# A change to a kernel

A Trainium2 kernel in raw Bass. Each change is traced through the code before it is run; then its result is given, and at the end why.

## The inputs

From the reference program:

~~~python
D_MODEL = 1024
BATCH = 1
SEQ = 1024
DEPTH = 2
DEC_BATCH = 8
DEC_SEQ = 4
PAST_LEN = 8192
PAGE_SIZE = 128
N_EVEN = (DEPTH + 1) // 2
N_ODD = DEPTH // 2
EPS = 1e-6
A_CH = 256
A_CONV = 31
B_HEAD_DIM = 64
B_HPG = 4
B_WINDOWS = (128, 512, 2048)
B_DILATIONS = (1, 4, 16)
B_GROUPS = 3
B_HEADS = B_GROUPS * B_HPG
B_SUB_WINDOW = 128
B_BLOCK = 128
N_BUCKETS = 32
MAX_DISTANCE = 2048
C_CH = 512
C_CONV = 3
D_CH = 512
D_GROUPS = 4
D_GROUP_CH = D_CH // D_GROUPS
D_CHUNK = 128
FFN_HIDDEN = -(-8 * D_MODEL // (3 * 256)) * 256
E_IN = 2 * A_CH + 3 * B_HEADS * B_HEAD_DIM
E_OUT_IN = A_CH + B_HPG * B_HEAD_DIM
O_IN = 3 * C_CH + 2 * D_CH
O_OUT_IN = C_CH + D_CH
kernel_name = "hybrid_confconv_dilattn_shortconv_gmlp_step"
~~~

The reference program's inputs, by name, type and shape:

~~~text
x_prompt: float32 [1, 1024, 1024]
x_sample: float32 [8, 4, 1024]
c_prompt: float32 [1, 1024]
c_sample: float32 [8, 1024]
state_a_conv: float32 [1, 8, 30, 256]
cache_b_kv0: float32 [1, 8, 128, 2, 4, 64]
cache_b_kv1: float32 [1, 8, 512, 2, 4, 64]
cache_b_kv2: float32 [1, 8, 2048, 2, 4, 64]
state_c_conv: float32 [1, 8, 2, 512]
rel_bias_table: float32 [32, 12]
ada_w: float32 [2, 1024, 6144]
ada_b: float32 [2, 6144]
norm_mix_g: float32 [2, 1024]
norm_ffn_g: float32 [2, 1024]
ffn_w_gate_up: float32 [2, 1024, 5632]
ffn_w_down: float32 [2, 2816, 1024]
final_norm_g: float32 [1024]
e_w_in: float32 [1, 1024, 2816]
a_conv_w: float32 [1, 31, 256]
a_conv_b: float32 [1, 256]
a_ln_g: float32 [1, 256]
a_ln_b: float32 [1, 256]
e_w_out: float32 [1, 512, 1024]
o_w_in: float32 [1, 1024, 2560]
c_conv_w: float32 [1, 3, 512]
c_conv_b: float32 [1, 512]
d_ln_g: float32 [1, 512]
d_ln_b: float32 [1, 512]
d_spatial_w: float32 [1, 4, 128, 128]
d_spatial_b: float32 [1, 4, 128]
o_w_out: float32 [1, 1024, 1024]
~~~

## The kernel

This version passes the check below. Parts that the changes do not touch are left out, as marked.

~~~python
from contextlib import ExitStack
from dataclasses import dataclass
import numpy as np
import concourse.bass as bass
from concourse import mybir
F32 = mybir.dt.float32
F32R = mybir.dt.float32r
ALU = mybir.AluOpType
ACT = mybir.ActivationFunctionType
AX_X = mybir.AxisListType.X
P = 128
D_MODEL = 1024
KT = D_MODEL // P
SEQ = 1024
NB, NS = 8, 4
S_TOK = NB * NS
TOK = SEQ + S_TOK
BLK = TOK // 3
# ... lines 19 to 21 left out
HPG, DH = 4, 64
# ... lines 23 to 27 left out
EPS = 1e-6
# ... lines 29 to 33 left out
V_ADA, V_MIX, V_FFN, V_FIN, V_AW, V_AB, V_ALG, V_ALB, V_CW, V_CB, V_DLG, V_DLB, V_ALL = (
# ... lines 35 to 41 left out
def shape_constants():
    ident = np.eye(P, dtype=np.float32)
# ... lines 44 to 64 left out
    own = (col_b[None] == row_b[:, None]) & (col_s[None] == row_s[:, None])
# ... lines 66 to 74 left out
    return {"other_step": other_step, "select": select, "ident": ident, "rel_prompt": prompt, "rel_sample": onehot, "mask_sample": mask, "row_step": steps,
            "pair_sum": np.tile(np.eye(S_TOK, 9, dtype=np.float32), (4, 1))}
# ... lines 77 to 131 left out
def make_plan():
# ... lines 133 to 148 left out
        items.append(Item(kind, weights=weights, col=col, unit=take("unit"),
                          big=take("big", 2 if kind == "project" else 8), **kw))
    def pieces(weights, col, **kw):
        made = []
# ... lines 153 to 160 left out
    def one(kind, count=0, **kw):
# ... lines 162 to 261 left out
    def down_pieces(weights, col, **kw):
        made = []
# ... lines 264 to 329 left out
def build_trunk(nc: bass.Bass, A: dict, O: dict):
# ... lines 331 to 341 left out
    R_MH, R_ML = region(4 * TILE4), region(4 * TILE4)
    R_W = region((NRAW + 2) * 8192)
    R_V = region(8192)
    R_T = region(KT * TILE4 // 2)
    def at(name, off, shape, dt=F32):
        return nc.alloc_sbuf_tensor_at(name, shape, dt, offset=off)[:]
    small = [top[0]]
    def keep(name, shape, dt=F32):
        size = (int(np.prod(shape[1:])) * 4 + 31) // 32 * 32
        small[0] += size
        return at(name, small[0] - size, shape, dt)
    x = at("x", R_X, [P, KT, TOK])
    h_hi = at("h_hi", R_HH, [P, KT, TOK], F32R)
    h_lo = at("h_lo", R_HL, [P, KT, TOK], F32R)
    mid_hi = at("mid_hi", R_MH, [P, 2, 2, TOK], F32R)
    mid_lo = at("mid_lo", R_ML, [P, 2, 2, TOK], F32R)
    w_raw = [at(f"w_raw{s}", R_W + 8192 * s, [P, 2048]) for s in range(NRAW)]
    w_lo = [at(f"w_lo{s}", R_W + 8192 * s, [P, 2048], F32R) for s in range(NRAW)]
    w_hi = [at(f"w_hi{s}", R_W + 8192 * (NRAW + s), [P, 2048], F32R) for s in range(2)]
    tmp = at("tmp", R_T, [P, 4, TOK])
# ... lines 362 to 369 stand in the diff
    mod = keep("mod", [P, 12, KT, 9])
    acc_s = keep("acc_s", [P, KT, S_TOK])
    new_qk = keep("new_qk", [P, 512])
# ... lines 373 to 410 left out
    bias = at("bias", R_T + 10624, [P, HPG, 256])
# ... lines 412 to 425 left out
    q_own = at("q_own", R_HL + 16896, [P, 4, 769])
    q_rows = at("q_rows", R_HL + 30496, [P, 6, 2, 4, 4])
# ... lines 428 to 433 stand in the diff
    ln_t = at("ln_t", R_ML, [P, 2, TOK])
    ws_raw = at("ws_raw", R_ML + 2 * TILE4, [P, 4, P])
# ... lines 436 to 440 left out
    nt = at("nt", R_MH, [P, KT, TOK])
# ... lines 442 to 446 left out
    d_o = nc.dram_tensor("scratch_o", (3, SEQ, 264), F32, kind="Internal").ap()
    d_kv = nc.dram_tensor("scratch_kv", (3, S_TOK, 512), F32, kind="Internal").ap()
    with ExitStack() as ctx:
# ... lines 450 to 461 left out
        def misc(q):
            return ps[:, misc_banks[misc_place[q][0]], :]
        def left(q):
            return misc_free[misc_place[q][0]]
        def sem(name):
            return ctx.enter_context(nc.semaphore(name))
        in_loaded, x_loaded, tabs_loaded = sem("in_loaded"), sem("x_loaded"), sem("tabs_loaded")
        raw_loaded = [sem(f"raw_loaded{s}") for s in range(NRAW)]
        w_hi_done, w_lo_done = sem("w_hi_done"), sem("w_lo_done")
        big_ready, misc_ready = sem("big_ready"), sem("misc_ready")
        big_free = [sem(f"big_free{s}") for s in range(2)]
        misc_free = [sem(f"misc_free{s}") for s in range(5)]
        dve_link, pool_link = sem("dve_link"), sem("pool_link")
        c_silu, consts_made, tab_made = sem("c_silu"), sem("consts_made"), sem("tab_made")
# ... lines 476 to 483 stand in the diff
        h_pool, h_dve = sem("h_pool"), sem("h_dve")
        ln_rs = sem("ln_rs")
        ln_sum, ln_sq, ln_sqsum, ln_scaled, ln_out = (
            sem("ln_sum"), sem("ln_sq"), sem("ln_sqsum"), sem("ln_scaled"), sem("ln_out"))
        mixed_hi, mixed_ready = sem("mixed_hi"), sem("mixed_ready")
        hid_hi, hid_lo = sem("hid_hi"), sem("hid_lo")
        st_packed, c_packed = sem("st_packed"), sem("c_packed")
        conv_step, st_stored = sem("conv_step"), sem("st_stored")
        bias_loaded, bias_fixed, k_stored, kv_stored = (
            sem("bias_loaded"), sem("bias_fixed"), sem("k_stored"), sem("kv_stored"))
        qk_half, sc_max, exp_done = sem("qk_half"), sem("sc_max"), sem("exp_done")
        o_stored = [sem(f"o_stored{s}") for s in range(4)]
        smp_loaded, sel_loaded, qw_zero, qw_made = sem("smp_loaded"), sem("sel_loaded"), sem("qw_zero"), sem("qw_made")
        cache_loaded = [sem(f"cache_loaded{s}") for s in range(3)]
        new_half, s_qked = sem("new_half"), sem("s_qked")
        s_max, s_exp, s_norm, v_used = sem("s_max"), sem("s_exp"), sem("s_norm"), sem("v_used")
        nat_loaded = [sem(f"nat_loaded{g}") for g in range(3)]
        comb_m, comb_e, comb_done = sem("comb_m"), sem("comb_e"), sem("comb_done")
        c_loaded, cpad_made, cst_stored, cconv_done = sem("c_loaded"), sem("cpad_made"), sem("cst_stored"), sem("cconv_done")
        d_loaded, wsT_made, wsS_loaded, vd_stored, yd_made = (
            sem("d_loaded"), sem("wsT_made"), sem("wsS_loaded"), sem("vd_stored"), sem("yd_made"))
        y_scaled, y_stored, caches_moved = sem("y_scaled"), sem("y_stored"), sem("caches_moved")
        def big_evacuated(e, t):
            e.wait_ge(big_free[t % 2], t // 2 + 1)
        def misc_evacuated(e, q):
            e.wait_ge(left(q), misc_place[q][1] + 1)
# ... lines 510 to 517 left out
        for it in dense_items:
# ... lines 519 to 524 left out
        ORDER = (2, 0, 1)
        TURN_OF_TILE = {n: 0 if n >= 6 else 1 if n < 2 else 2 for n in range(9)}
        OUT_ORDER = (6, 7, 8, 0, 1, 2, 3, 4, 5)
        def cols(turn):
            b = ORDER[turn]
# ... lines 530 to 541 stand in the diff
        x_tiles = [it.x for it in plan if it.kind == "x_in"]
        use_at = {(it.of or it).unit: i for i, it in enumerate(plan) if (it.of or it).unit is not None}
# ... lines 544 to 550 left out
        for i, it in enumerate(plan):
# ... lines 552 to 592 left out
        def _(sp):
# ... lines 594 to 620 left out
            def load_cache(c):
# ... lines 622 to 632 left out
                rows = [A[f"cache_b_kv{g}"][0, b, :, kv].rearrange("w h e -> w (h e)") for g in range(3)]
# ... lines 634 to 637 left out
            def store_tokens(g):
                made = [tokens_misc["tokens_v", g, 6], tokens_misc["tokens_v", g, 7], tokens_misc["tokens_new", g, 0]]
# ... lines 640 to 642 left out
                for kv, src in ((0, k_rows), (1, v_toks[g % 2])):
                    if g == 0:
                        sp.dma_start(dst[:, kv, :], src[:, 0 if kv == 0 else 7, :]).then_inc(k_stored, 16)
                    elif g == 1:
                        rows = src[:, 0:4, :] if kv == 0 else src[:, 1:8:2, :]
# ... lines 648 to 718 left out
        def _(act):
            def split_hi(u):
                r = raw_of[u]
                act.wait_ge(raw_loaded[r.slot], 16 * r.turn)
                if u >= 2:
                    act.wait_ge(*unit_end[u - 2])
                act.activation(w_hi[u % 2], w_raw[r.slot], ACT.Copy).then_inc(w_hi_done, 1)
            def evacuate(t, func, dst, **kw):
                act.wait_ge(big_ready, t + 1)
                return act.activation(blocks(dst), big(t)[:, :, 0:BLK], func, **kw).then_inc(big_free[t % 2], 1)
            def square0(k):
                if k >= 3:
                    act.wait_ge(sq0_summed, k - 2)
                dst = tmp[:, 2, 0:SEQ] if k == 0 else tmp[:, 3, 0:SEQ] if k % 2 else sq_first[:, 0:SEQ]
                act.activation(dst, x[:, k, 0:SEQ], ACT.Square).then_inc(sq0_made, 1)
# ... lines 734 to 742 stand in the diff
                    act.wait_ge(xn_made, 24 * n + 8 * turn + k + 1)
                    if turn == 0 and k == 0:
                        act.wait_ge(scales_made, n + 1)
                    shift, src, dst = mod[:, c, k, 0:1], nt[:, k, cols(turn)], h_hi[:, k, cols(turn)]
                    if k in LO_DVE:
                        act.activation(dst, src, ACT.Identity, bias=shift).then_inc(nhi_act, 1)
                    else:
                        act.activation(src, src, ACT.Identity, bias=shift).then_inc(aff_made, 1)
# ... lines 751 to 760 stand in the diff
            def exponents(g, i):
                step, nk = 16 * g + i, P * key_tiles(g, i // 2)
                act.wait_ge(sc_max, step + 1)
                for h in range(2):
                    o = o_rows[:, step % 4, :]
                    last = act.activation(sc[:, i % 2, h * nk:h * nk + nk], sc[:, i % 2, h * nk:h * nk + nk],
                                          ACT.Exp, bias=o[:, 130 + h:131 + h], accum_out=o[:, 128 + h:129 + h])
                last.then_inc(exp_done, 1)
            def leave(it, m):
# ... lines 770 to 776 left out
                elif it.role == "f_up":
                    big_evacuated(act, t)
                    act.activation(mid_hi[:, it.j % 2, m, :], tmp[:, m, :], ACT.Copy).then_inc(hid_hi, 1)
# ... lines 780 to 807 left out
            for it in plan:
# ... lines 809 to 813 left out
                elif it.kind == "ada":
# ... lines 815 to 819 left out
                    act.activation(ada_rows[rows_at(it.k)], misc(it.misc)[:, 0:256], ACT.Copy)\
                        .then_inc(left(it.misc), 1)
                elif it.kind == "x_in":
                    if it.k % 2:
                        act.wait_ge(big_ready, it.x + 1)
                        act.activation(x[:, it.k, 0:SEQ].rearrange("p (b n) -> p b n", b=2), big(it.x)[:, 0:2, :], ACT.Copy)
                        act.activation(x[:, it.k, SEQ:TOK], big(it.x)[:, 2, 0:S_TOK], ACT.Copy)\
                            .then_inc(big_free[it.x % 2], 1)
# ... lines 828 to 865 stand in the diff
                            act.wait_ge(big_ready, t + 1)
                            act.activation(y_rows[0:rows, m, :].rearrange("p (b n) -> p b n", b=2), big(t)[0:rows, 0:2, :],
                                           ACT.Copy).then_inc(big_free[t % 2], 1)
                elif it.kind == "project":
                    if it.first is None and it.unit + 1 in unit_end:
                        split_hi(it.unit + 1)
# ... lines 872 to 910 left out
                elif it.kind == "attend_store":
# ... lines 912 to 914 left out
                    rows = d_o[g][:, 132 * a:132 * a + 132]
# ... lines 916 to 938 left out
                elif it.kind == "ln_var":
# ... lines 940 to 944 left out
                    for m in range(it.nt):
                        act.wait_ge(ln_scaled, 2 if it.which == "a" else first + m + 1)
                        G, B = (V_ALG, V_ALB) if it.which == "a" else (V_DLG, V_DLB)
                        if it.which == "a":
                            act.activation(s if m == 0 else q, v[:, m, :], ACT.Silu, bias=vecs[:, B + m:B + m + 1],
                                           scale=vecs[:, G + m:G + m + 1]).then_inc(ln_out, 1)
                        else:
                            act.activation(v[:, m, :], v[:, m, :], ACT.Identity, bias=vecs[:, B + m:B + m + 1],
                                           scale=vecs[:, G + m:G + m + 1]).then_inc(ln_out, 1)
# ... lines 954 to 1006 left out
        def _(dve):
            link = [0]
            def own(ins):
                link[0] += 1
                ins.then_inc(dve_link, 1)
                dve.wait_ge(dve_link, link[0])
# ... lines 1013 to 1027 left out
            def residual(it, i):
                t, d = it.of.big + i, it.of
                dve.wait_ge(big_ready, t + 1)
                for bank, turn, m in parts(i):
                    c = cols(turn)
                    ins = dve.scalar_tensor_tensor(x[:, m, c], big(t)[:, bank, 0:c.stop - c.start],
                                                   mod[:, 6 * d.layer + d.gate, m, 0:1], x[:, m, c], ALU.mult, ALU.add)
                    if ORDER[turn] == 2:
                        ins = dve.tensor_tensor(acc_s[:, m, :], big(t)[:, bank, LAST:BLK], acc_s[:, m, :], ALU.add)
                ins.then_inc(big_free[t % 2], 1)
            def gate_sample(it):
                gate = mod[:, 6 * it.of.layer + it.of.gate, :, 1:9].unsqueeze(3).to_broadcast([P, KT, NB, NS])
                big_evacuated(dve, it.of.big + 2)
# ... lines 1041 to 1067 stand in the diff
                    .then_inc(affs_made, 1)
            def sample_low(it):
                dve.wait_ge(xs_hi, it.n + 1)
                dve.tensor_tensor(h_lo[:, :, SEQ:TOK], nt[:, :, SEQ:TOK], h_hi[:, :, SEQ:TOK].bitcast(F32), ALU.subtract)\
                    .then_inc(xs_lo, 1)
            def lows(it, turn, ks):
                c = cols(turn)
                for k in ks:
                    hi_made(dve, it.n, turn, k)
                    dve.scalar_tensor_tensor(h_lo[:, k, c], nt[:, k, c], mod[:, 6 * it.layer + 3 * it.which, k, 0:1],
                                             h_hi[:, k, c].bitcast(F32), ALU.add, ALU.subtract).then_inc(h_dve, 1)
            def scaled_and_low(it, turn):
                for k in range(0, KT, 2):
                    scaled(it, turn, (k, k + 1))
                    if k:
                        lows(it, turn, (k - 2,))
                lows(it, turn, (KT - 2,))
# ... lines 1085 to 1096 left out
            def leave(it, m):
# ... lines 1098 to 1142 left out
                if it.role == "f_up":
                    for m in range(2):
                        dve.wait_ge(hid_hi, hidden_done(it, m))
                        low(mid_lo[:, it.j % 2, m, :], mid_hi[:, it.j % 2, m, :], tmp[:, m, :]).then_inc(hid_lo, 1)
                if it.role == "c_out":
                    for m in range(2):
                        dve.wait_ge(mixed_hi, 4 + 2 * it.j + m + 1)
                        ins = low(mid_lo[:, it.j, m, :], mid_hi[:, it.j, m, :], tmp[:, m, :])
                    ins.then_inc(mixed_ready, 1)
            for it in plan:
                if it.kind == "setup":
# ... lines 1154 to 1159 stand in the diff
                    dve.tensor_copy(vecs[:, 0:V_ALL], misc(it.vec)[:, 0:V_ALL]).then_inc(left(it.vec), 1)
                    dve.wait_ge(misc_ready, it.c + 1)
                    c_tile = misc(it.c)[:, 0:9 * KT].rearrange("p (k c) -> p k c", k=KT)
                    dve.tensor_copy(cs[:, :, 0:9], c_tile).then_inc(left(it.c), 1)
                    dve.wait_ge(tabs_loaded, 16 * 6)
                    dve.wait_ge(misc_ready, it.ext + 1)
                    own(dve.tensor_copy(st_fm, misc(it.ext)[:, 0:2 * NB * EXT_A]))
                    dve.tensor_copy(tab_s, tab.rearrange("k (g h) -> k g h", g=3).unsqueeze(3)
                                    .to_broadcast([N_BUCKETS, 3, HPG, S_TOK])).then_inc(left(it.ext), 1)
                    dve.tensor_copy(tab_b[0:N_BUCKETS], tab.unsqueeze(2).to_broadcast([N_BUCKETS, 12, P])).then_inc(tab_made, 1)
                elif it.kind == "x_in":
                    if it.k % 2 == 0:
                        dve.wait_ge(big_ready, it.x + 1)
                        dve.tensor_copy(x[:, it.k, 0:SEQ].rearrange("p (b n) -> p b n", b=2), big(it.x)[:, 0:2, :])
                        dve.tensor_copy(x[:, it.k, SEQ:TOK], big(it.x)[:, 2, 0:S_TOK]).then_inc(big_free[it.x % 2], 1)
                    if it.k:
                        add_square(it.k - 1)
                elif it.kind == "rel":
# ... lines 1178 to 1181 left out
                    for n in range(2):
# ... lines 1183 to 1191 left out
                        dve.engine_nop().then_inc(left(q), 1)
                elif it.kind == "ada_out":
# ... lines 1194 to 1196 left out
                    dve.tensor_tensor(mod[:, 6 * layer + cb // 4, 2 * (cb % 4):2 * (cb % 4) + 2, :],
                                      misc(it.misc)[:, 0:18].rearrange("p (m c) -> p m c", m=2),
                                      vecs[:, col:col + 2].unsqueeze(2).to_broadcast([P, 2, 9]), ALU.add)\
                        .then_inc(left(it.misc), 1)
                elif it.kind == "norm":
# ... lines 1202 to 1231 stand in the diff
                            scaled(it, 0, (0, 1))
# ... lines 1233 to 1255 stand in the diff
                        dve.wait_ge(big_ready, t + 1)
                        dve.tensor_copy(y_rows[0:rows, m, :].rearrange("p (b n) -> p b n", b=2), big(t)[0:rows, 0:2, :])\
                            .then_inc(big_free[t % 2], 1)
                    for i in range(8):
# ... lines 1260 to 1266 stand in the diff
                        elif i == 5:
# ... lines 1268 to 1281 stand in the diff
                        leave(it, m)
                elif it.kind == "part":
                    if it.k == KT - 1:
                        leave(it.of, it.m)
                elif it.kind == "a_state":
                    for m in range(2):
                        big_evacuated(dve, by_role["a_lin", 0].big + m)
                    dve.tensor_copy(st_fm.rearrange("p (m b t) -> p m b t", m=2, b=NB), ext_s[:, :, :, NS:NS + EXT_A])\
                        .then_inc(st_packed, 1)
                elif it.kind == "conv":
# ... lines 1292 to 1295 left out
                    for sample in range(2):
# ... lines 1297 to 1302 left out
                        else:
                            dve.wait_ge(conv_step, 4 * (k - 1) + 2 * m + sample + 1)
                            ins = dve.scalar_tensor_tensor(dst, src, w, dst, ALU.mult, ALU.add)
                        ins.then_inc(conv_step, 1)
                elif it.kind == "c_conv":
# ... lines 1308 to 1315 left out
                    for k in range(C_CONV):
                        for m in range(2):
                            w = vecs[:, V_CW + 4 * k + 2 * it.j + m:V_CW + 4 * k + 2 * it.j + m + 1]
                            for sample in range(2):
# ... lines 1320 to 1326 left out
                                else:
                                    dve.wait_ge(cconv_done, before - 4 + 2 * m + sample + 1)
                                    ins = dve.scalar_tensor_tensor(dst, src, w, dst, ALU.mult, ALU.add)
# ... lines 1330 to 1342 left out
                elif it.kind == "attend_qk":
# ... lines 1344 to 1354 left out
                    ins = dve.tensor_tensor(s, misc(q)[:, 0:2 * nk].rearrange("p (h k) -> p h k", h=2),
# ... lines 1356 to 1366 left out
                elif it.kind == "ln_sum":
# ... lines 1368 to 1375 left out
                    for m in range(1, it.nt):
                        ins = dve.tensor_tensor(s, v[:, 0, :] if m == 1 else s, v[:, m, :], ALU.add)
# ... lines 1378 to 1380 left out
                elif it.kind == "ln_mean":
# ... lines 1382 to 1384 left out
                    for m in range(it.nt):
                        ins = dve.scalar_tensor_tensor(blocks(v[:, m, :]), big(it.big)[:, :, 0:BLK], -float(D_MODEL // C),
# ... lines 1387 to 1426 left out
                elif it.kind == "s_soft":
# ... lines 1428 to 1436 left out
                    ins = dve.tensor_tensor(p_s[:, 0:P], T[:, 0, 0:P], bias_s[:, 0, 0:P], ALU.add)
                    for g in (1, 2):
                        for st in range(NS):
                            at_ = P * (4 * g - 3 + st)
                            ins = dve.scalar_tensor_tensor(p_s[:, at_:at_ + P], T[:, g, P * st:P * st + P],
# ... lines 1442 to 1457 left out
                elif it.kind == "comb":
                    rows = nat.rearrange("p g n a c -> p g (n a) c")
# ... lines 1460 to 1464 left out
                    for g in range(3):
                        ins = dve.tensor_tensor(C[:, 1 + g], C[:, 0], rows[:, g, :, 130:132], ALU.subtract)
                    ins.then_inc(comb_m, 1)
                    dve.wait_ge(comb_e, 1)
                    for g in range(3):
                        ins = dve.tensor_tensor(C[:, 4 + g], C[:, 1 + g], rows[:, g, :, 128:130], ALU.mult)
# ... lines 1471 to 1474 left out
                    for g in range(3):
                        ins = dve.tensor_tensor(C[:, 1 + g], C[:, 1 + g], C[:, 7], ALU.mult)
                    own(ins)
                    O_ = [rows[:, g, :, 0:128].rearrange("p n (h d) -> p n h d", h=2) for g in range(3)]
                    for g in range(3):
                        ins = dve.tensor_tensor(O_[g], O_[g], C[:, 1 + g].unsqueeze(3).to_broadcast([P, 16, 2, DH]), ALU.mult)
# ... lines 1481 to 1483 left out
                elif it.kind == "s_out":
                    dve.wait_ge(misc_ready, it.misc + 1)
                    acc = misc(it.misc)[:, 0:128].rearrange("p (a h t) -> p a h t", a=2, h=2)
# ... lines 1487 to 1555 left out
        def _(pool):
            link = [0]
            def own(ins):
                link[0] += 1
                ins.then_inc(pool_link, 1)
                pool.wait_ge(pool_link, link[0])
# ... lines 1562 to 1569 left out
            def move_caches(b):
                for g in range(3):
                    W = WINDOWS[g]
                    src = A[f"cache_b_kv{g}"][0, b, NS:W].rearrange("w k h e -> (w k h e)")
# ... lines 1574 to 1587 stand in the diff
                    hi_made(pool, it.n, turn, k)
                    pool.tensor_tensor(h_lo[:, k, c], nt[:, k, c], h_hi[:, k, c].bitcast(F32), ALU.subtract).then_inc(h_pool, 1)
# ... lines 1590 to 1595 left out
            for it in plan:
# ... lines 1597 to 1604 left out
                elif it.kind == "rel":
# ... lines 1606 to 1614 left out
                    misc_evacuated(pool, it.rels)
                    pool.dma_start(d_bias, bias_s0.rearrange("p g n -> p (g n)")).then_inc(rel_stored, 16)
                elif it.kind == "norm":
                    pool.wait_ge(rel_stored, 32)
                    for turn in range(3):
                        lows(it, turn, (1, 3, 5, 7))
                        if turn == 0:
                            split_lo(1)
# ... lines 1623 to 1636 stand in the diff
                elif it.kind == "part":
                    if it.splits and it.of.unit + 1 in unit_end:
# ... lines 1639 to 1703 left out
        def _(pe):
# ... lines 1705 to 1707 left out
            def misc_slot(q):
                if misc_place[q][1]:
                    pe.wait_ge(left(q), misc_place[q][1])
# ... lines 1711 to 1731 left out
            def project_as_made(u, t, it):
# ... lines 1733 to 1740 left out
                for turn in range(3):
                    for k0 in (0, 4):
                        for m in range(2):
                            if turn == 0 and k0 == 0:
                                big_slot(t + m)
                            for k in range(k0, k0 + 4):
                                if m == 0:
                                    hi_made(pe, n, turn, k)
                                    if turn == 0 and k == 0:
# ... lines 1750 to 1758 stand in the diff
                        for m in range(2):
# ... lines 1760 to 1765 stand in the diff
                halves = [w.rearrange("p (k n) -> p k n", k=2) for w in (w_hi[u % 2], w_lo[raw_of[u].slot])]
                for i in range(8):
                    big_slot(t + i)
                    for bank, turn, m in parts(i):
                        c = slice(ORDER[turn] * BLK, ORDER[turn] * BLK + BLK)
                        for k in range(2):
# ... lines 1772 to 1790 stand in the diff
                halves = [w.rearrange("p (k n) -> p k n", k=2) for w in (w_hi[u % 2], w_lo[raw_of[u].slot])]
                for n in range(KT) if only is None else (only,):
# ... lines 1793 to 1799 left out
            for it in plan:
# ... lines 1801 to 1843 left out
                elif it.kind == "ada":
# ... lines 1845 to 1849 left out
                    for k in range(KT):
                        j = S_TOK * (k % 4)
                        mm = pe.matmul(misc(it.misc)[j:j + S_TOK, 0:256], cs[:, k, :], w[:, k, :],
                                       start=(k < 4), stop=(k >= 4), skip_group_check=True)
                    mm.then_inc(misc_ready, 1)
                elif it.kind == "ada_out":
                    misc_evacuated(pe, ada_misc[it.k])
                    misc_slot(it.misc)
                    for m in range(2):
                        mm = pe.matmul(misc(it.misc)[:, 9 * m:9 * m + 9], ada_rows[rows_at(it.k)][:, m * P:m * P + P], pair_sum,
# ... lines 1860 to 1867 stand in the diff
                        pe.wait_ge(hid_lo, hidden_done(d, 1))
                    else:
                        pe.wait_ge(mixed_ready, d.ready)
                    if d.src in ("mid", "hidden"):
                        down_blocks(it, mid_hi[:, d.slot], mid_lo[:, d.slot])
                    else:
# ... lines 1874 to 1881 stand in the diff
                                if k == 0:
                                    pe.wait_ge(y_scaled, 8 * (TURN_OF_TILE[n] + 1))
                                mm = pe.transpose(big(t)[0:rows, k // 4, (k % 4) * P:(k % 4) * P + P],
                                                  nt[:, k, n * P:n * P + rows], ident)
# ... lines 1886 to 2046 left out
                elif it.kind == "s_out":
                    misc_slot(it.misc)
                    acc = misc(it.misc)[:, 0:128].rearrange("p (a r) -> p a r", a=2)
# ... lines 2050 to 2057 left out
                    for b in range(NB):
                        for a in range(2):
                            out = acc[:, a, :].rearrange("p (h t) -> p h t", h=2)[:, :, 16 * (b % 2) + b // 2:16 * (b % 2) + 16:4]
                            mm = pe.matmul(out, o_sum[:, b // 2, 256 * (b % 2) + P * a:256 * (b % 2) + P * a + P],
                                           select[:, a, b % 2, :], start=False, stop=(b == NB - 1 and a == 1),
                                           skip_group_check=True)
# ... lines 2064 to 2096 left out
                elif it.kind == "spatial":
                    pe.wait_ge(ln_out, 2 + 4)
                    for n in range(9):
                        q, rows = it.tok + n, P if n < 8 else S_TOK
# ... lines 2101 to 2121 left out
def kernel(**inputs):
# ... lines 2123 to 2126 left out
    for name, a in {**inputs, **shape_constants()}.items():
        a = np.ascontiguousarray(a)
        arrays[f"in_{name}"] = a
        A[name] = nc.dram_tensor(f"in_{name}", a.shape, mybir.dt.from_np(a.dtype), kind="ExternalInput").ap()
# ... lines 2131 to 2135 left out
~~~

## The check

Each version is built for the chip and then run in the instruction-level simulator with its race detector on. The run must end, and the outputs must be finite and agree with the reference within bounds. A version can fail by a data race, a semaphore race, a deadlock, NaN or inf, wrong values, a read of memory that it has not written, or a refusal by the build. The simulator fills memory that was never written with NaN and refuses most reads of bytes that still belong to an earlier tile.

## Change 1, to the kernel above

~~~diff
--- before.py
+++ after.py
@@ -362,8 +362,8 @@
     ident = keep("ident_sb", [P, P])
     mean_w = keep("mean_w", [P, P])
     pair_sum = keep("pair_sum_sb", [P, 9])
-    vecs = keep("vecs", [P, V_ALL + 2])
-    warm = vecs[:, V_ALL + 1:V_ALL + 2]
+    vecs = keep("vecs", [P, V_ALL + 3])
+    warm, eps_root = vecs[:, V_ALL + 1:V_ALL + 2], vecs[:, V_ALL + 2:V_ALL + 3]
     eps = vecs[:, V_ALL:V_ALL + 1]
     cs = keep("cs", [P, KT, S_TOK])
     small_cs = small[0] - 1024
@@ -428,6 +428,10 @@
     comb = at("comb", R_HL + 29312, [P, 8, 16, 2])
     other_step = at("other_step", R_HL + 30336, [P, NS])
     select = at("select", R_HL + 30368, [P, 2, 2, 2 * NS])
+    squares_sb = tmp.rearrange("p k n -> p (k n)").rearrange("p (s n) -> p s n", n=BLK)
+    parts_sb = at("parts_sb", R_V, [P, 2, BLK])
+    diag = at("diag", R_V + 2816, [88, 2, 4, 88])
+    roots = at("roots", R_V + 5632, [88, 2, 2, 4])
     cext_p = at("cext_p", R_T + 2 * TILE4, [P, 2, EXT_C + SEQ])
     cext_s = at("cext_s", small_cs, [P, 2, NB, EXT_C + NS])
     u_fm = at("u_fm", R_MH, [P, 4, TOK])
@@ -476,8 +480,9 @@
         rel_stored, x_stored = sem("rel_stored"), sem("x_stored")
         x_back = [sem(f"x_back{s}") for s in range(2)]
         sq0_made, sq0_summed = sem("sq0_made"), sem("sq0_summed")
-        sq_made, sq_summed, sqs_summed, xn_made = sem("sq_made"), sem("sq_summed"), sem("sqs_summed"), sem("xn_made")
-        rs_made = sem("rs_made")
+        sq_made, sqs_made, xs_added, xn_made = sem("sq_made"), sem("sqs_made"), sem("xs_added"), sem("xn_made")
+        mean_parts, part_copied, mean_made = sem("mean_parts"), sem("part_copied"), sem("mean_made")
+        root_made, diag_made = sem("root_made"), sem("diag_made")
         scales_made, aff_made, affs_made = sem("scales_made"), sem("aff_made"), sem("affs_made")
         nhi_act = sem("nhi_act")
         xs_hi, xs_lo = sem("xs_hi"), sem("xs_lo")
@@ -530,12 +535,10 @@
             return slice(b * BLK, SEQ if b == 2 else b * BLK + BLK)
         def parts(i):
             return [(j % 3, j // KT, j % KT) for j in range(3 * i, 3 * i + 3)]
-        def sums(n, turn, m):
-            return 21 * (n - 1) + 7 * turn + m
         def sq_tile(n, turn, m):
-            c = (sums(n, turn, m) - 1) % 6
-            return tmp[:, 2, cols(turn)] if m == 0 else \
-                tmp[:, c // 3, BLK * (c % 3):BLK * (c % 3) + cols(turn).stop - cols(turn).start]
+            return squares_sb[:, (8 * turn + m) % 12, 0:cols(turn).stop - cols(turn).start]
+        def norm_turn(n, turn):
+            return 3 * n + turn + 1
         def rows_at(k):
             return 0 if k < 8 else 1 if k < 24 else 2
         ada_outs = [it for it in plan if it.kind == "ada_out"]
@@ -734,9 +737,15 @@
             def squares(it, i):
                 big_evacuated(act, it.of.big + i)
                 for bank, turn, m in parts(i):
-                    if m and sums(it.n, turn, m) > 6:
-                        act.wait_ge(sq_summed, sums(it.n, turn, m) - 6)
+                    if 8 * turn + m >= 12:
+                        act.wait_ge(mean_parts, norm_turn(it.n, (8 * turn + m - 12) // 8))
                     act.activation(sq_tile(it.n, turn, m), x[:, m, cols(turn)], ACT.Square).then_inc(sq_made, 1)
+            def sample_squares(it):
+                act.wait_ge(xs_added, it.n)
+                act.activation(squares_sb[:, 0:8, SEQ - 2 * BLK:BLK], x[:, :, SEQ:TOK], ACT.Square).then_inc(sqs_made, 1)
+            def copy_parts(it, turn):
+                act.wait_ge(mean_parts, norm_turn(it.n, turn))
+                act.activation(parts_sb[:, turn % 2, :], misc(it.misc + turn)[:, 0:BLK], ACT.Copy).then_inc(part_copied, 1)
             def highs(it, turn, ks):
                 n, c = it.n, 6 * it.layer + 3 * it.which
                 for k in ks:
@@ -751,10 +760,9 @@
                         act.wait_ge(aff_made, 12 * n + 4 * turn + k // 2 + 1)
                         act.activation(dst, src, ACT.Copy).then_inc(nhi_act, 1)
             def root(it, turn):
-                q, b = it.misc + turn, ORDER[turn]
-                act.wait_ge(misc_ready, q + 1)
-                act.activation(tmp[:, 3, b * BLK:b * BLK + BLK], misc(q)[:, 0:BLK], ACT.Sqrt, bias=eps[:, 0:1])\
-                    .then_inc(rs_made, 1)
+                act.wait_ge(mean_made, norm_turn(it.n, turn))
+                act.activation(roots[:, turn % 2, 0, :], misc(it.misc + turn)[0:88, 384:388], ACT.Sqrt,
+                               bias=eps_root[0:88], scale=2.0 ** -20).then_inc(root_made, 1)
             def sample_high(it):
                 act.wait_ge(affs_made, it.n + 1)
                 act.activation(h_hi[:, :, SEQ:TOK], nt[:, :, SEQ:TOK], ACT.Copy).then_inc(xs_hi, 1)
@@ -828,38 +836,46 @@
                     big_evacuated(act, it.x)
                     square0(it.k)
                 elif it.kind == "norm":
-                    for turn in range(3):
-                        root(it, turn)
+                    copy_parts(it, 0)
+                    root(it, 0)
+                    copy_parts(it, 1)
+                    root(it, 1)
                     sample_high(it)
-                    for turn in range(3):
-                        highs(it, turn, range(KT))
-                        if turn == 0:
-                            split_hi(1)
+                    highs(it, 0, range(KT))
+                    split_hi(1)
+                    copy_parts(it, 2)
+                    root(it, 2)
+                    highs(it, 1, range(KT))
+                    highs(it, 2, range(KT))
                 elif it.kind == "bound":
                     act.activation(warm, eps[:, 0:1], ACT.Sqrt)
                     if it.of.unit + 1 in unit_end:
                         split_hi(it.of.unit + 1)
                     for i in range(8):
+                        if i == 3:
+                            sample_squares(it)
+                            copy_parts(it, 0)
+                        elif i == 4:
+                            root(it, 0)
                         squares(it, i)
-                        if i == 4:
-                            root(it, 0)
-                        elif i == 6:
-                            root(it, 1)
                         if it.role == "norm":
-                            if i == 4:
+                            if i == 5:
                                 highs(it, 0, (0, 1))
-                            elif i == 5:
                                 sample_high(it)
                             elif i == 6:
                                 highs(it, 0, (2, 3))
+                        if i == 6:
+                            copy_parts(it, 1)
+                    root(it, 1)
                     if it.role == "norm":
                         highs(it, 0, (4, 5, 6, 7))
-                        root(it, 2)
+                    copy_parts(it, 2)
+                    root(it, 2)
+                    if it.role == "norm":
                         split_hi(it.of.unit + 2)
                         highs(it, 1, range(KT))
                         highs(it, 2, range(KT))
                     else:
-                        root(it, 2)
                         for i in range(1, 9, 2):
                             t, m = it.out + i, OUT_ORDER[i]
                             rows = P if m < 8 else S_TOK
@@ -1041,27 +1057,34 @@
                 big_evacuated(dve, it.of.big + 1)
                 own(dve.tensor_tensor(acc_s.rearrange("p k (b s) -> p k b s", b=NB),
                                       acc_s.rearrange("p k (b s) -> p k b s", b=NB), gate, ALU.mult))
-                own(dve.tensor_tensor(x[:, :, SEQ:TOK], x[:, :, SEQ:TOK], acc_s, ALU.add))
-            def sample_squares(it):
-                own(dve.tensor_tensor(acc_s, x[:, :, SEQ:TOK], x[:, :, SEQ:TOK], ALU.mult))
-                dve.tensor_reduce(tmp[:, 2, SEQ:TOK], acc_s.rearrange("p k s -> p s k"), AX_X, ALU.add).then_inc(sqs_summed, 1)
-                dve.wait_ge(sqs_summed, it.n + 1)
+                dve.tensor_tensor(x[:, :, SEQ:TOK], x[:, :, SEQ:TOK], acc_s, ALU.add).then_inc(xs_added, 1)
+                dve.wait_ge(xs_added, it.n)
                 own(dve.memset(acc_s, 0.0))
             def root(it, turn):
-                c = slice(ORDER[turn] * BLK, ORDER[turn] * BLK + BLK)
-                dve.wait_ge(rs_made, 3 * it.n + turn + 1)
-                dve.reciprocal(tmp[:, 3, c], tmp[:, 3, c]).then_inc(left(it.misc + turn), 1)
-                misc_evacuated(dve, it.misc + turn)
+                r = roots[:, turn % 2]
+                dve.wait_ge(root_made, norm_turn(it.n, turn))
+                own(dve.reciprocal(r[:, 1, :], r[:, 0, :]))
+                dve.tensor_tensor(diag[:, turn % 2], ident[0:88, 0:88].unsqueeze(1).to_broadcast([88, 4, 88]),
+                                  r[:, 1, :].unsqueeze(2).to_broadcast([88, 4, 88]), ALU.mult).then_inc(diag_made, 1)
+            def rooted(it, turn):
+                dve.wait_ge(misc_ready, it.misc + turn + 1)
+            def root_used(it, turn, made):
+                dve.wait_ge(*made)
+                dve.engine_nop().then_inc(left(it.misc + turn), 1)
             def scaled(it, turn, ks):
                 c = cols(turn)
+                if 0 in ks:
+                    rooted(it, turn)
                 for k in ks:
                     dve.scalar_tensor_tensor(nt[:, k, c], x[:, k, c], mod[:, 6 * it.layer + 3 * it.which + 1, k, 0:1],
-                                             tmp[:, 3, c], ALU.mult, ALU.mult).then_inc(xn_made, 1)
+                                             misc(it.misc + turn)[:, 0:c.stop - c.start], ALU.mult, ALU.mult).then_inc(xn_made, 1)
+                if KT - 1 in ks:
+                    root_used(it, turn, (xn_made, 24 * it.n + 8 * turn + KT))
             def sample_affine(it):
                 c = 6 * it.layer + 3 * it.which
                 s = nt[:, :, SEQ:TOK].rearrange("p k (b s) -> p k b s", b=NB)
                 own(dve.tensor_tensor(nt[:, :, SEQ:TOK], x[:, :, SEQ:TOK],
-                                      tmp[:, 3, SEQ:TOK].unsqueeze(1).to_broadcast([P, KT, S_TOK]), ALU.mult))
+                                      misc(it.misc)[:, SEQ - 2 * BLK:BLK].unsqueeze(1).to_broadcast([P, KT, S_TOK]), ALU.mult))
                 dve.wait_ge(scales_made, it.n + 1)
                 own(dve.tensor_tensor(s, s, mod[:, c + 1, :, 1:9].unsqueeze(3).to_broadcast([P, KT, NB, NS]), ALU.mult))
                 dve.tensor_tensor(s, s, mod[:, c, :, 1:9].unsqueeze(3).to_broadcast([P, KT, NB, NS]), ALU.add)\
@@ -1154,6 +1177,7 @@
                     own(dve.memset(cs, 0.0))
                     dve.memset(mean_w, 1.0 / D_MODEL)
                     dve.memset(eps, EPS)
+                    dve.memset(eps_root, EPS / 2 ** 20)
                     dve.memset(tab_b[N_BUCKETS:N_BUCKETS + 1, :, :], 1.0)
                     dve.memset(acc_s, 0.0).then_inc(consts_made, 1)
                     dve.wait_ge(misc_ready, it.vec + 1)
@@ -1202,30 +1226,28 @@
                     for t in x_tiles:
                         big_evacuated(dve, t)
                     add_square(KT - 1)
-                    sample_squares(it)
+                    own(dve.tensor_tensor(acc_s, x[:, :, SEQ:TOK], x[:, :, SEQ:TOK], ALU.mult))
+                    own(dve.tensor_reduce(tmp[:, 2, SEQ:TOK], acc_s.rearrange("p k s -> p s k"), AX_X, ALU.add))
+                    dve.memset(acc_s, 0.0).then_inc(sq0_summed, 1)
                     scales(it)
                     root(it, 0)
+                    root(it, 1)
                     dve.wait_ge(scales_made, it.n + 1)
                     dve.wait_ge(rel_stored, 32)
                     scaled(it, 0, (0, 1))
                     sample_affine(it)
-                    scaled(it, 0, (2, 3))
-                    lows(it, 0, (0,))
+                    scaled(it, 0, (2, 3, 4, 5, 6, 7))
+                    lows(it, 0, (0, 2, 4, 6))
                     sample_low(it)
-                    scaled(it, 0, (4, 5))
-                    lows(it, 0, (2,))
-                    scaled(it, 0, (6, 7))
-                    lows(it, 0, (4, 6))
-                    for turn in (1, 2):
-                        root(it, turn)
-                        scaled_and_low(it, turn)
+                    scaled_and_low(it, 1)
+                    root(it, 2)
+                    scaled_and_low(it, 2)
                 elif it.kind == "bound" and it.role == "norm":
                     scales(it)
                     for i in range(8):
                         residual(it, i)
                         if i == 2:
                             gate_sample(it)
-                            sample_squares(it)
                         elif i == 4:
                             root(it, 0)
                             dve.wait_ge(scales_made, it.n + 1)
@@ -1233,23 +1255,28 @@
                         elif i == 5:
                             sample_affine(it)
                             scaled(it, 0, (2, 3))
-                    scaled(it, 0, (4, 5, 6, 7))
+                        elif i == 6:
+                            scaled(it, 0, (4, 5, 6, 7))
+                    root(it, 1)
                     if it.n == 3:
                         dve.wait_ge(vd_stored, 16)
                     lows(it, 0, (0, 2, 4, 6))
                     sample_low(it)
                     big_evacuated(dve, it.of.big + 5)
-                    for turn in (1, 2):
-                        if turn == 2:
-                            big_evacuated(dve, it.of.big + 7)
-                        root(it, turn)
-                        scaled_and_low(it, turn)
+                    scaled_and_low(it, 1)
+                    big_evacuated(dve, it.of.big + 7)
+                    root(it, 2)
+                    scaled_and_low(it, 2)
                 elif it.kind == "bound":
                     def finals(turn, ks):
                         c = slice(cols(turn).start, ORDER[turn] * BLK + BLK)
+                        if 0 in ks:
+                            rooted(it, turn)
                         for k in ks:
-                            dve.scalar_tensor_tensor(nt[:, k, c], x[:, k, c], vecs[:, V_FIN + k:V_FIN + k + 1], tmp[:, 3, c],
-                                                     ALU.mult, ALU.mult).then_inc(y_scaled, 1)
+                            dve.scalar_tensor_tensor(nt[:, k, c], x[:, k, c], vecs[:, V_FIN + k:V_FIN + k + 1],
+                                                     misc(it.misc + turn)[:, 0:BLK], ALU.mult, ALU.mult).then_inc(y_scaled, 1)
+                        if KT - 1 in ks:
+                            root_used(it, turn, (y_scaled, 8 * turn + KT))
                     def rows_out(i):
                         t, m = it.out + i, OUT_ORDER[i]
                         rows = P if m < 8 else S_TOK
@@ -1260,7 +1287,6 @@
                         residual(it, i)
                         if i == 2:
                             gate_sample(it)
-                            sample_squares(it)
                         elif i == 4:
                             root(it, 0)
                             finals(0, (0, 1))
@@ -1268,14 +1294,15 @@
                             finals(0, (2, 3, 4))
                         elif i == 6:
                             finals(0, (5, 6, 7))
+                    root(it, 1)
                     big_evacuated(dve, it.of.big + 5)
-                    root(it, 1)
                     finals(1, range(KT))
                     rows_out(0)
                     big_evacuated(dve, it.of.big + 7)
                     root(it, 2)
+                    rows_out(2)
                     finals(2, range(KT))
-                    for i in range(2, 9, 2):
+                    for i in range(4, 9, 2):
                         rows_out(i)
                 elif it.kind == "project":
                     for m in range(2):
@@ -1574,14 +1601,6 @@
                     dst = O[f"kv{g}_sample"][0, b, 0:W - NS].rearrange("w k h e -> (w k h e)")
                     pool.dma_start(dst.rearrange("(n c) -> n c", c=2048), src.rearrange("(n c) -> n c", c=2048))\
                         .then_inc(caches_moved, 16)
-            def add_squares(it, i):
-                for bank, turn, m in parts(i):
-                    if m:
-                        pool.wait_ge(sq_made, 24 * (it.n - 1) + 8 * turn + m + 1)
-                        if sums(it.n, turn, m) > 1:
-                            pool.wait_ge(sq_summed, sums(it.n, turn, m) - 1)
-                        acc = tmp[:, 2, cols(turn)]
-                        pool.tensor_tensor(acc, acc, sq_tile(it.n, turn, m), ALU.add).then_inc(sq_summed, 1)
             def lows(it, turn, ks):
                 c = cols(turn)
                 for k in ks:
@@ -1623,14 +1642,10 @@
                 elif it.kind == "bound":
                     if it.of.unit + 1 in unit_end:
                         split_lo(it.of.unit + 1)
-                    for i in range(8):
-                        add_squares(it, i)
-                        if i == 6 and it.role == "norm":
-                            if it.n == 3:
-                                pool.wait_ge(vd_stored, 16)
-                            lows(it, 0, (1, 3))
                     if it.role == "norm":
-                        lows(it, 0, (5, 7))
+                        if it.n == 3:
+                            pool.wait_ge(vd_stored, 16)
+                        lows(it, 0, (1, 3, 5, 7))
                         lows(it, 1, (1, 3, 5, 7))
                         split_lo(it.of.unit + 2)
                         lows(it, 2, (1, 3, 5, 7))
@@ -1750,9 +1765,13 @@
                                         pe.wait_ge(xs_hi, n + 1)
                                 products(turn, 0, k, m)
                                 products(turn, 1, k, m)
-                    if turn == 0 and it.kind == "bound":
-                        mean_square(it, 2)
+                            if turn == 0 and k0 == 0 and m == 0 and it.kind == "bound":
+                                root_spread(it, 1)
+                    if turn == 0:
+                        mean_parts_of(it, 2)
                     for k in range(KT):
+                        if turn == 0 and k == 4:
+                            mean_of(it, 2)
                         lo_made(pe, n, turn, k)
                         if turn == 0 and k == 0:
                             pe.wait_ge(xs_lo, n + 1)
@@ -1760,6 +1779,8 @@
                             mm = products(turn, 2, k, m)
                             if turn == 2 and k == KT - 1:
                                 mm.then_inc(big_ready, 1)
+                    if turn == 0:
+                        root_spread(it, 2)
             def down_blocks(it, x_hi, x_lo):
                 u, t = it.of.unit, it.of.big
                 pe.wait_ge(w_lo_done, u + 1)
@@ -1772,19 +1793,43 @@
                             for n, (s, xt) in enumerate(((0, x_hi), (0, x_lo), (1, x_hi))):
                                 mm = pe.matmul(big(t + i)[:, bank, 0:BLK], halves[s][:, k, m * P:m * P + P], xt[:, k, c],
                                                start=(k == 0 and n == 0), stop=(k == 1 and n == 2))
+                        if (turn, m) == (1, 4):
+                            mean_parts_of(it, 0)
+                        elif (turn, m) == (2, 0):
+                            root_spread(it, 0)
                     mm.then_inc(big_ready, 1)
-                    if i in (4, 6):
-                        mean_square(it, (i - 4) // 2)
-            def mean_square(it, turn):
+                    if i == 4:
+                        mean_of(it, 0)
+                    elif i == 6:
+                        mean_parts_of(it, 1)
+                    elif i == 7:
+                        mean_of(it, 1)
+            def mean_parts_of(it, turn):
                 q, b = it.misc + turn, ORDER[turn]
+                misc_slot(q)
                 if it.kind == "norm":
-                    pe.wait_ge(sq0_summed, 7)
+                    pe.wait_ge(sq0_summed, 8)
+                    mm = pe.matmul(misc(q)[:, 0:BLK], mean_w, tmp[:, 2, b * BLK:b * BLK + BLK], start=True, stop=True)
                 else:
-                    pe.wait_ge(sq_summed, sums(it.n, turn, 7))
-                if b == 2:
-                    pe.wait_ge(sqs_summed, it.n + 1)
-                misc_slot(q)
-                pe.matmul(misc(q)[:, 0:BLK], mean_w, tmp[:, 2, b * BLK:b * BLK + BLK], start=True, stop=True).then_inc(misc_ready, 1)
+                    pe.wait_ge(sq_made, 24 * (it.n - 1) + 8 * turn + 8)
+                    if b == 2:
+                        pe.wait_ge(sqs_made, it.n)
+                    for m in range(KT):
+                        j = S_TOK * (m % 4)
+                        mm = pe.matmul(misc(q)[j:j + S_TOK, 0:BLK], mean_w[:, 0:S_TOK], squares_sb[:, (8 * turn + m) % 12, :],
+                                       start=(m < 4), stop=(m >= 4), skip_group_check=True)
+                mm.then_inc(mean_parts, 1)
+            def mean_of(it, turn):
+                pe.wait_ge(part_copied, norm_turn(it.n, turn))
+                rows = S_TOK if it.kind == "norm" else P
+                for j in range(4):
+                    mm = pe.matmul(misc(it.misc + turn)[0:88, 384 + j:385 + j], parts_sb[0:rows, turn % 2, 88 * j:88 * j + 88],
+                                   pair_sum[0:rows, 0:1], start=True, stop=True)
+                mm.then_inc(mean_made, 1)
+            def root_spread(it, turn):
+                pe.wait_ge(diag_made, norm_turn(it.n, turn))
+                pe.matmul(misc(it.misc + turn)[:, 0:BLK], mean_w[0:88, :], diag[:, turn % 2].rearrange("p j t -> p (j t)"),
+                          start=True, stop=True).then_inc(misc_ready, 1)
             def down(u, t, x_hi, x_lo, only=None):
                 if only in (None, 0):
                     pe.wait_ge(w_lo_done, u + 1)
@@ -1860,8 +1905,12 @@
                                        start=True, stop=True)
                     mm.then_inc(misc_ready, 1)
                 elif it.kind == "norm":
-                    for turn in range(3):
-                        mean_square(it, turn)
+                    mean_parts_of(it, 0)
+                    mean_parts_of(it, 1)
+                    for turn in range(2):
+                        mean_of(it, turn)
+                    for turn in range(2):
+                        root_spread(it, turn)
                 elif it.kind == "bound":
                     d = it.of
                     if d.src == "hidden":
@@ -1874,8 +1923,14 @@
                         down_blocks(it, h_hi[:, 2 * d.slot:2 * d.slot + 2, :], h_lo[:, 2 * d.slot:2 * d.slot + 2, :])
                     if it.role == "final":
                         for i, n in enumerate(OUT_ORDER):
-                            if i == 3:
-                                mean_square(it, 2)
+                            if i == 1:
+                                root_spread(it, 1)
+                            elif i == 2:
+                                mean_parts_of(it, 2)
+                            elif i == 3:
+                                mean_of(it, 2)
+                            elif i == 5:
+                                root_spread(it, 2)
                             t, rows = it.out + i, P if n < 8 else S_TOK
                             big_slot(t)
                             for k in range(KT):
~~~

### Trace

1. Hunks in order.
- `vecs` gets one more column, `eps_root`.
- `squares_sb` views `tmp` as 12 slots of 352. `parts_sb`, `diag` and `roots` lie in R_V.
- Semaphores: `sq_summed`, `sqs_summed`, `rs_made` go. `sqs_made`, `xs_added`, `mean_parts`, `part_copied`, `mean_made`, `root_made`, `diag_made` come.
- `sq_tile` rotates over 12 slots; `norm_turn` is added.
- ACT: `squares`, `sample_squares`, `copy_parts`, `root`, and the norm/bound orders.
- DVE: `gate_sample`, `root`, `rooted`, `root_used`, `scaled`, `sample_affine`, `finals`, `eps_root` memset, `sq0_summed` to 8.
- Pool: `add_squares` goes and `lows` regroups.
- PE: `mean_parts_of`, `mean_of`, `root_spread` replace `mean_square`, in down_blocks, project_as_made, norm and final.

2. Sizes. TOK = 1056 and BLK = 352. `tmp` holds 4·1056 = 4224 floats = 12·352. `parts_sb` takes 2·352·4 = 2816 bytes, `diag` 2·4·88·4 = 2816 (to 5632), `roots` 64 (to 5696). R_V is 8192 bytes, so all fit. `vecs` grows by at most 32 bytes; `small_cs` is computed after `cs` and moves with it.

3. Arithmetic. In a bound, tile m goes to rows j..j+31, j = 32·(m%4), weighted 1/1024. Each quadrant gets m with start and m+4 without, so each `first_mm` clears only its own quadrant, as the Trainium skill's PSUM page describes for trn2. Do partitions 0, 32, 64 and 96 then sum to the mean? `pair_sum` is `np.tile(np.eye(32, 9), (4, 1))`, whose column 0 is one exactly there. In the norm item the full `mean_w` repeats the mean on all partitions, and `rows = S_TOK` picks partition 0 alone. Both are right.

4. `mean_of` puts token 88j+t at partition t, column 384+j. Its four start flags clear bits, not data, so earlier columns stay. ACT computes sqrt(mean·2^-20 + EPS·2^-20) = sqrt(mean+EPS)/1024. The reciprocal is 1024/sqrt, and `diag[p,j,t]` = ident[p,t]·r[p,j]. `root_spread` with 1/1024 gives column 88j+t = 1/sqrt on every partition. The scale cancels. Zeros of ident times finite roots give no NaN. Operands are fp32, with K 88 or 128, M 88 or 128, and N at most 352 inside one bank.

5. Slots. Turn 0 uses 0..7, turn 1 uses 8..11 and 0..3, turn 2 uses 4..11. Index 12 waits `norm_turn(n, 0)`, 19 also (7//8 = 0), and 20 waits turn 1 (8//8) before reusing slot 8. Turn 0 writes columns 0..319 and `sample_squares` writes 320..351 of slots 0..7, so the PE's 352-wide read is complete: it waits `sq_made` 24(n-1)+8 and `sqs_made` n. The next norm's index 0 has no such wait, but ACT ran `copy_parts(it, 2)` after that read.

6. Bound, first half. ACT at i=3 waits `xs_added` n, which DVE gives at i=2, then `mean_parts` for turn 0. PE gives that in i=4 after j=12 = (1,4); it needs big slot t+4, freed by residual(2), and squares 0..7, made by i=2. ACT continues. PE ends i=4, posts `big_ready`, and `mean_of` waits `part_copied`, already on its way. ACT's root at i=4 gives `root_made`. DVE, past residual(4), builds `diag`. PE spreads after j=16 in i=5, whose slot was freed by residual(3). DVE's `scaled` waits for it before residual(5), while PE needs nothing from residual(5). No cycle.

7. Bound, second half. ACT squares(6) includes j=20, waiting `mean_parts` turn 1. PE issues that after i=6 and needs `sq_made` 16, reached in i=5. ACT copies it at i=6 and PE runs `mean_of(it, 1)` after i=7. ACT and DVE root(1) follow their loops. PE in the projection does m=0, k=0..3 (highs made in i=5 and i=6), then `root_spread(it, 1)`. ACT highs 4..7 let PE reach `mean_parts_of(it, 2)`. Turn-0 lows 0..3 come from DVE and Pool before either needs turn 2. PE reaches k=4 and `mean_of(it, 2)`, then ACT passes root(2) and makes turn-1 highs. DVE's turn-1 lows wait on those. DVE root(2) then feeds PE's spread after turn 0. No cycle.

8. Does a misc bank shared by turn 0 and turn 2 block `misc_slot`? `root_used` for turn 0 comes with k=7 in i=6, or inside the norm's `scaled(it, 0, (2, …, 7))`, both before DVE depends on turn 2. It waits `xn_made` 24n+8·turn+8, exactly the writes made. `sample_affine`, which also reads that bank, runs earlier under `own`. The release is sound.

9. Norm item. PE does parts 0 and 1, means 0 and 1, spreads 0 and 1. ACT's copy(0), root(0), copy(1), root(1) match. `sq0_summed`: `square0`'s waits fit seven sums for k=1..7, and the memset makes eight; the body of `add_square` is left out. The acc_s memset has no own wait, yet DVE's root(0) waits for a chain starting at PE's wait for 8. Turn 2 moves into project_as_made. The plan's lines that place norm and its project are left out; the printed order resembles the bound's.

10. Final item. PE i=1 spreads turn 1 (DVE root(1) after its loop); i=2 forms parts 2 and needs the tile freed by rows_out(0), after finals(1). At i=3 `mean_of(it, 2)` runs before the tile that ACT frees only after root(2). At i=4 tile out+2 is needed, which `rows_out(2)` frees ahead of finals(2). At i=5 the spread of turn 2 precedes the transpose needing `y_scaled` 24. Moving `rows_out(2)` forward avoids the one possible cycle.

11. Reuse of small buffers. `parts_sb[0]` at turn 2 follows ACT's wait on `mean_made` turn 0. `diag[0]` at turn 2 follows DVE's `rooted(it, 0)`. `roots[0]` at turn 2 follows `mean_made` 2, which PE issues after waiting `diag_made` 0. PE, ACT and DVE take turns in the misc bank through `mean_parts`, `part_copied`, `mean_made`, `root_made`, `diag_made`, `misc_ready`, so no bank collision shows. `scaled` has one PSUM tensor and one SBUF tensor, within the one-PSUM-input limit.

12. `gate_sample`: `xs_added` reaches n at bound n, and DVE waits for it before clearing acc_s. ACT squares x instead of acc_s, so that clear cannot collide. Pool loses `sq_made` waits but `hi_made` still gates each low on highs, hence on residuals.

13. Other tenants of R_V are in left-out lines, so whether a late token store still reads it cannot be settled. The printed lines show no conflict.

14. Weighing: no fault is established. The riskiest new access is ACT's write to `parts_sb` in R_V. Inside the norm it is closed by `act.wait_ge(mean_made, …)`; against a late token store only hidden lines could close it. The most delicate order, the turn-2 chain through the projection, closes with `mean_of(it, 2)` at k=4. The forecast is a pass.

Verdict before the run: it passes the check (chance of passing: 82 in 100).

### Result

The version passed the check. It also gave the right result on a Trainium2 chip.

## Why change 1 passed

A near version deadlocked:

~~~text
DeadlockException: Deadlock detected!
simulate(): machine quiescent with 19 timeline(s) still parked — deadlock:
  core 0 I-22217: parked on SemWait { wait: SyncWait { sync_type: semaphore, id: 111, ant_name: Some("big_free1"), wait_mode: sem_ge_imm, wait_value: Some(188), wait_reg: None }, receive_overhead_ns: 12 }
  core 0 I-22282: parked on SemWait { wait: SyncWait { sync_type: semaphore, id: 96, ant_name: Some("barrier_Pool_Activation_PE_DVE_SP_gather"), wait_mode: sem_ge_imm, wait_value: Some(4), wait_reg: None }, receive_overhead_ns: 8 }
[cut]
~~~

From that version to this one:

~~~diff
--- before.py
+++ after.py
@@ -1301,6 +1301,7 @@
                     big_evacuated(dve, it.of.big + 7)
                     root(it, 2)
+                    rows_out(2)
                     finals(2, range(KT))
-                    for i in range(2, 9, 2):
+                    for i in range(4, 9, 2):
                         rows_out(i)
                 elif it.kind == "project":
~~~

The easiest place to break is the final item, where PE must obtain an output tile before it can issue the matmul DVE is waiting for. At `i == 4` PE runs `big_slot(t)` for tile out+4. By the two-slot rotation, that needs tile out+2 to be emptied. DVE empties it in `rows_out(2)`. Only at `i == 5` does PE issue `root_spread(it, 2)`, whose `misc_ready` opens `rooted(it, turn)` in `finals(2, range(KT))`.

With `rows_out(2)` ahead of `finals(2, range(KT))`, the tile is freed first. It can be read that early because i=2 is tile 8 in `OUT_ORDER`, a turn-0 tile.

The near version called `rows_out(2)` only after the finals: PE waited for DVE's evacuation, and DVE for PE's later spread. The message shows a wait on `big_free1` for 188. By the printed `t // 2 + 1`, 188 is the evacuation of tile 375. With out = 373 that is out+2, so the fit is likely. The message does not name the waiting engine. The rule, that a wait cannot be met by work queued behind it on a blocked engine, comes from the code; the message confirms a deadlock.

The trace in hindsight. The forecast was right. Step 10 decided it: it traced tile out+4 to `rows_out(2)` and saw that moving it forward breaks the cycle. Step 14 then ranked "the turn-2 chain through the projection" as the most delicate order; the near run failed with only the final item's order differing. Step 4's "K 88 or 128, M 88 or 128" is false: `mean_of` in the norm has K 32 (`rows = S_TOK`), and the bound's `mean_parts_of` has M 32 (`mean_w[:, 0:S_TOK]`). The sizes remain legal. Steps 9 and 13 rested partly on left-out lines: `add_square`, the items after the norm and other users of R_V. The pass settles those doubts for the checked run; the chip run gave the right result too.

To carry over. When a computation is split into several PE steps placed between output tiles, follow each tile slot to the instruction that frees it, and check that this instruction does not sit behind a wait for a PE step issued after that tile.
